# A change to a kernel

A Trainium2 kernel in raw Bass. Each change is traced through the code before it is run; then its result is given, and at the end why.

## The inputs

From the reference program:

~~~python
D_MODEL = 1024
BATCH = 1
SEQ = 512
DEPTH = 2
GRID_W = 64
CTX_LEN = 256
EPS = 1e-6
F32 = jnp.float32
HEAD_DIM = 64
GROUP_W = D_MODEL // 2
D_FF = 256 * ((8 * D_MODEL // 3 + 255) // 256)
N_MOD = 9
NA_HEADS = GROUP_W // HEAD_DIM
NA_WIN_R = 8
NA_WIN_C = 16
NA_QBLK = 16
NA_STRIP = NA_QBLK + NA_WIN_C
SSD_HEADS = GROUP_W // HEAD_DIM
SSD_P = HEAD_DIM
SSD_GROUPS = 2
SSD_STATE = 128
SSD_CONV = 4
SSD_CHUNK = 128
SSD_CONV_CH = GROUP_W + 2 * SSD_GROUPS * SSD_STATE
LRU_W = GROUP_W
LRU_BLOCKS = LRU_W // HEAD_DIM
LRU_BS = LRU_W // LRU_BLOCKS
LRU_CONV = 4
LRU_C = 8.0
DIFF_HEADS = GROUP_W // (2 * HEAD_DIM)
DIFF_QBLK = 128
ROPE_BASE = 10000.0
AB_SPLITS = (GROUP_W, GROUP_W, GROUP_W, GROUP_W, SSD_CONV_CH, 2 * SSD_HEADS)
AB_IN = sum(AB_SPLITS)
CD_SPLITS = (LRU_W, LRU_W, GROUP_W, GROUP_W, GROUP_W)
CD_IN = sum(CD_SPLITS)
kernel_name = 'hybrid_na_ssd_rglru_diffattn_prefix_dit'
~~~

The reference program's inputs, by name, type and shape:

~~~text
x: float32 [1, 512, 1024]
c: float32 [1, 1024]
ctx: float32 [1, 256, 1024]
c_ctx: float32 [1024]
w_mod: float32 [2, 1024, 9216]
b_mod: float32 [2, 9216]
norm_g: float32 [2, 3, 1024]
ffn_w1: float32 [2, 2, 1024, 2816]
ffn_w3: float32 [2, 2, 1024, 2816]
ffn_w2: float32 [2, 2, 2816, 1024]
ab_w_in: float32 [1, 1024, 3088]
ab_w_out: float32 [1, 1024, 1024]
na_q_g: float32 [1, 64]
na_k_g: float32 [1, 64]
na_rpb: float32 [1, 8, 15, 31]
ssd_conv_w: float32 [1, 4, 1024]
ssd_conv_b: float32 [1, 1024]
ssd_dt_bias: float32 [1, 2, 8]
ssd_a_log: float32 [1, 2, 8]
ssd_d: float32 [1, 8]
ssd_norm_g: float32 [1, 512]
cd_w_in: float32 [1, 1024, 2560]
cd_w_out: float32 [1, 1024, 1024]
lru_conv_w: float32 [1, 4, 512]
lru_conv_b: float32 [1, 512]
lru_wa: float32 [1, 2, 8, 64, 64]
lru_ba: float32 [1, 2, 512]
lru_wx: float32 [1, 2, 8, 64, 64]
lru_bx: float32 [1, 2, 512]
lru_lambda: float32 [1, 2, 512]
diff_q_g: float32 [1, 64]
diff_k_g: float32 [1, 64]
diff_lambda: float32 [1, 4, 64]
diff_subln_g: float32 [1, 128]
~~~

## The kernel

This version passes the check below. Parts that the changes do not touch are left out, as marked.

~~~python
from contextlib import ExitStack
import numpy as np
import concourse.bass as bass
import concourse.mybir as mybir
from concourse.alu_op_type import AluOpType as ALU
F32 = mybir.dt.float32
F32R = mybir.dt.float32r
ACT = mybir.ActivationFunctionType
AX = mybir.AxisListType
P = 128
D = 1024
NLAT, NCTX = 512, 256
T = NLAT + NCTX
KC = D // P
DFF = 2816
FC = DFF // P
FH = FC // 2
NMT = 9 * KC
# ... lines 19 to 25 stand in the diff
LSEG = ((0, NLAT, 0),)
HALVES = "tokens in blocks of 128, the even ones in one bank of PSUM and the odd ones in the other"
STRIP0 = (0, 8, 24, 32)
STRIP_OFF = (0, 8, 8, 16)
PE_MINI = (1, 3, 5, 7, 9, 11, 13)
DVE_MINI = (0, 2, 4, 6, 8, 10, 12, 14, 15)
# ... lines 32 to 40 left out
AB_IN_T, AB_OUT_T, CD_IN_T, CD_OUT_T = 24, 8, 20, 8
UP, DOWN = 2 * FH, KC
FFN_T = 2 * (UP + DOWN)
BASE = {}
_t = 0
for _name, _n in (("ffn0", FFN_T), ("ab_in", AB_IN_T), ("ab_out", AB_OUT_T), ("ffn1", FFN_T),
                  ("ffn2", FFN_T), ("cd_in", CD_IN_T), ("cd_out", CD_OUT_T), ("ffn3", FFN_T)):
# ... lines 48 to 60 left out
def build(nc, dr):
    ctx = ExitStack()
    with ctx:
        arena0 = 2048
        def at(name, shape, word, dt=F32):
            return nc.alloc_sbuf_tensor_at(name, shape, dt, offset=arena0 + 4 * word)
# ... lines 67 to 69 left out
        xh = at("xh", [P, KC, TX], w, F32R); w += KC * TX
        XL = w
        xl = at("xl", [P, KC, TX], w, F32R); w += KC * TX
# ... lines 73 to 88 left out
        rstd = at("rstd", [P, T], w); w += T
        con = at("con", [P, NCON], w); w += NCON
        par = at("par", [P, NPAR], w); w += (NPAR + 7) // 8 * 8
        M = at("M", [P, 2 * NMT, 2], w); w += 4 * NMT
        modA = at("modA", [P, 6, KC, 2], w); w += 6 * KC * 2
        modG = at("modG", [P, 6, KC, 2], w); w += 6 * KC * 2
# ... lines 95 to 101 stand in the diff
            return con[:, CCOL[n][0]:CCOL[n][1]]
        def pr(n):
            return par[:, PCOL[n][0]:PCOL[n][1]]
        mini = [at(f"mini{j}", [P, D], XH + j * D) for j in range(2 * KC)]
        gmini = [at(f"gmini{s}", [P, 4, D], H + 4 * D + s * 8 * D) for s in range(2)]
        scb0 = at("scb0", [P, 2, D], MR)
        scb = at("scb", [P, 2, D], SQ)
        g1u, hfu = sq[1], sq[0]
        hxh, hxl = at("hxh", [P, KC, TX], H, F32R), at("hxl", [P, KC, TX], H + KC * TX, F32R)
# ... lines 111 to 116 left out
        vT = at("vT", [P, 4, T], w); w += 4 * T
# ... lines 118 to 122 left out
        vsa = at("vsa", [P, 6, 512], XH + 4 * TX)
        vsb = at("vsb", [P, 4, 512], XL + 4 * TX)
# ... lines 125 to 137 left out
        hsa = at("hsa", [P, 6, 512], XH + 4 * TX)
        hsb = at("hsb", [P, 4, 512], XL + 4 * TX)
# ... lines 140 to 150 left out
        k2 = at("k2", [P, 4, T], w); w += 4 * T
        q2 = at("q2", [P, 4, NLAT], w); w += 4 * NLAT
        LR = w
        vT2 = at("vT2", [P, 4, T], w); w += 4 * T
        vtok = at("vtok", [P, NT, 512], w); w += NT * 512
        xc = at("xc", [P, 4, T], w); w += 4 * T
# ... lines 157 to 162 stand in the diff
                          for q, n in enumerate(("lR", "lA", "lI", "lX")))
        ATT = (TB, XL + 4 * TX)
        pr2 = [[at(f"pb{q}{s}", [P, T], ATT[q] + s * T) for s in range(2)] for q in range(2)]
        wb = [at(f"wb{q}", [P, T], ATT[q] + 2 * T) for q in range(2)]
        wtb = [at(f"wtb{q}", [P, T], ATT[q] + 3 * T) for q in range(2)]
        ovb = [at(f"ovb{s}", [P, 512], TB + s * T) for s in range(2)]
        fw = [FREE]
        def small(name, shape, dt=F32):
            n = 1
            for s_ in shape[1:]:
                n *= s_
            t_ = at(name, shape, fw[0], dt)
            fw[0] += (n + 7) // 8 * 8
            assert fw[0] <= LIMIT, (name, fw[0], LIMIT)
            return t_
        assert FREE <= LIMIT
        wdt, wdh, wdl = small("wdt", [P, P]), small("wdh", [P, P], F32R), small("wdl", [P, P], F32R)
# ... lines 180 to 186 stand in the diff
        B6, B7 = B67[:, 0:512], B67[:, 512:1024]
        def sem(name):
            return ctx.enter_context(nc.semaphore(name))
        par_landed, con_landed, x_landed, out_stored = sem("par_landed"), sem("con_landed"), sem("x_landed"), sem("out_stored")
        raw_landed = [sem("raw_landed0"), sem("raw_landed1")]
        hi_done, lo_done, mm_done = sem("hi_done"), sem("lo_done"), sem("mm_done")
# ... lines 193 to 199 left out
        scb0_landed, scb0_ready, scb_landed, scb_ready = (sem("scb0_landed"), sem("scb0_ready"), sem("scb_landed"),
                                                          sem("scb_ready"))
        sc_ready, eps_set, prep_done = sem("sc_ready"), sem("eps_set"), sem("prep_done")
        sq_done, ssq_acc, norm_sum, act_chain, rstd_ready = (sem("sq_done"), sem("ssq_acc"), sem("norm_sum"),
                                                             sem("act_chain"), sem("rstd_ready"))
        u_scaled, u_hi, u_ready, u_read, u_gate = (sem(n) for n in ("u_scaled", "u_hi", "u_ready", "u_read", "u_gate"))
# ... lines 206 to 212 stand in the diff
        st2 = small("st2", [P, 4, 8])
        hsq, hrs = small("hsq", [P, 3, 16]), small("hrs", [P, 16])
        qg2 = small("qg2", [P, 2])
        fw[0] = FREE
        onq = [at(f"onq{s}", [P, 512], SQ + 2048 + 512 * s) for s in range(2)]
        onq += [small(f"onq{s + 2}", [P, 512]) for s in range(2)]
        junk = small("junk", [P, P])
        wdt_landed, wdt_hi, wdt_lo, dt_mm, dt_copied, dt_turned, dt_abs, dt_exp, dt_set, dve_chain = (
            sem(n) for n in ("wdt_landed", "wdt_hi", "wdt_lo", "dt_mm", "dt_copied", "dt_turned", "dt_abs", "dt_exp", "dt_set", "dve_chain"))
        sql_set, kq_sq, kq_sum, kq_ln, kq_rs, kq_done = (sem(n) for n in ("sql_set", "kq_sq", "kq_sum", "kq_ln", "kq_rs", "kq_done"))
        pad_zero, conv_tap, conv_done, cv_ready = (sem(n) for n in ("pad_zero", "conv_tap", "conv_done", "cv_ready"))
        rb_landed, mask_landed, bm_zero, bm_ready = (sem(n) for n in ("rb_landed", "mask_landed", "bm_zero", "bm_ready"))
        vst_ready = sem("vst_ready")
        vt_done, vs_ready, s_done, nmax_ready, p_ready, pn_ready, tr_done, pt_ready, pv_done, inv_ready = (
            sem(n) for n in ("vt_done", "vs_ready", "s_done", "nmax_ready", "p_ready", "pn_ready", "tr_done", "pt_ready",
                             "pv_done", "inv_ready"))
# ... lines 229 to 244 left out
        CD, CDO = BASE["cd_in"], BASE["cd_out"]
# ... lines 246 to 272 left out
        FIRST_TILE = {1: BASE["ab_in"], 2: BASE["ffn1"], 3: BASE["ffn2"], 4: BASE["cd_in"], 5: BASE["ffn3"]}
        def unnormed(n):
            return (hxh, hxl) if n in (2, 5) else (xh, xl)
# ... lines 276 to 288 left out
        def _(sp):
# ... lines 290 to 327 left out
            load_tiles(AB, AB_IN_T, dr["abin"], KC)
# ... lines 329 to 339 left out
            load_tiles(CD, 2, dr["cdin"], KC)
            sp.wait_ge(psum_free[0], CD // 2)
            sp.wait_ge(psum_free[1], CD // 2)
            sp.dma_start(rope[:], dr["rope"]).then_inc(rope_landed, 16)
            load_tiles(CD + 2, CD_IN_T - 2, dr["cdin"], KC, 2)
# ... lines 345 to 353 left out
        def _(pe):
            def weights_ready(t, slot, n):
                pe.wait_ge(lo_done, t + 1)
                if not (isinstance(n, int) and n == 0):
                    pe.wait_ge(psum_free[slot], n)
            def gemm_step(slot, k, nk, rh, rl, segs):
                W, L = wh[slot][:, k * P:(k + 1) * P], wl[slot][:, k * P:(k + 1) * P]
                if segs is HALVES:
                    def tokens(r, h):
                        return r[:, k, 0:T].rearrange("p (j h t) -> p h j t", h=2, t=P)[:, h]
                    def bank(h):
                        return G[slot][:, 512 * h:512 * h + T // 2].rearrange("p (j t) -> p j t", t=P)
                    for h in range(2):
                        pe.matmul(bank(h), W, tokens(rh, h), start=(k == 0), stop=False)
                    for h in range(2):
                        pe.matmul(bank(h), W, tokens(rl, h), start=False, stop=False)
                    for h in range(2):
                        mm = pe.matmul(bank(h), L, tokens(rh, h), start=False, stop=(k == nk - 1))
                    return mm
                for a, b, _s in segs:
                    pe.matmul(G[slot][:, a:b], W, rh[:, k, a:b], start=(k == 0), stop=False)
                for a, b, _s in segs:
                    pe.matmul(G[slot][:, a:b], W, rl[:, k, a:b], start=False, stop=False)
                for a, b, _s in segs:
                    mm = pe.matmul(G[slot][:, a:b], L, rh[:, k, a:b], start=False, stop=(k == nk - 1))
                return mm
            def gemm(t, slot, n, nk, rh, rl, segs, ready=None):
                weights_ready(t, slot, n)
                for k in range(nk):
                    if ready is not None:
                        ready(k)
                    mm = gemm_step(slot, k, nk, rh, rl, segs)
                mm.then_inc(mm_done, 1)
            def gemm_pair(t, rh, rl, segs, ready):
                for s in range(2):
                    weights_ready(t + s, s, t // 2)
                for k in range(KC):
                    ready(k)
                    for s in range(2):
# ... lines 393 to 398 stand in the diff
                    pe.matmul(NP[:, a:b], cst("ones"), ssq[:, a:b], start=True, stop=False)
                pe.wait_ge(sq_done, 8 * (n + 1))
                for a, b, _s in segs:
                    mm = pe.matmul(NP[:, a:b], cst("ones"), sq[1][:, a:b], start=False, stop=True)
                mm.then_inc(norm_sum, 1)
            def gemm_unnormed(t, n, segs):
                uh, ul = (hxh, hxl) if n in (2, 5) else (xh, xl)
                e = NLAT if segs is SEGS else NLAT // 2
                ns = segs[-1][1]
                for s in range(2):
                    weights_ready(t + s, s, t // 2)
                    for k in range(KC):
# ... lines 411 to 420 left out
                        if k == KC - 1:
                            mm.then_inc(mm_done, 1)
                        elif s == 1 and n in IN_PLACE:
# ... lines 424 to 426 left out
            def ffn(f, n, base, segs):
                gsegs = HALVES if segs is SEGS else segs
                for h in range(2):
                    b = base + h * (UP + DOWN)
                    hb = (2 * f + h) * FH
                    def xn(k):
                        pe.wait_ge(xn_ready, 8 * n + k + 1)
                    def hid(k):
                        pe.wait_ge(h_ready, hb + k + 1)
                    def pair(i):
                        for s in range(2):
                            gemm(i * 2 + (b + s), s, i + b // 2, KC, xh, xl, gsegs)
                    done = 0
                    if h == 0 and n == 0:
                        gemm_pair(b, xh, xl, gsegs, xn)
# ... lines 442 to 449 stand in the diff
                    d = b + UP
                    with pe.Fori(0, DOWN // 2) as i:
                        for s in range(2):
                            gemm(i * 2 + (d + s), s, i + d // 2, FH, hh, hl, gsegs, hid if s == 0 else None)
            def ab_in_pe():
                b = AB
# ... lines 456 to 464 stand in the diff
                        if i:
                            pe.wait_ge(kq_ln, i)
                        for a, e, _s in SEGS:
                            pe.matmul(NP[:, a:e], blkr[:], sqh[:, a:e], start=True, stop=False)
                            mm = pe.matmul(NP[:, a:e], blkr[:], sql[:, a:e], start=False, stop=True)
                        mm.then_inc(kq_sum, 1)
                    if c == 10:
                        pe.wait_ge(wdt_lo, 1)
                        for k in range(KC):
                            wk = slice(16 * k, 16 * k + 16)
                            for W, X in ((wdh, xh), (wdh, xl), (wdl, xh)):
                                for a, e, _s in SEGS:
                                    mm = pe.matmul(B67[0:16, a:e], W[:, wk], X[:, k, a:e], start=(k == 0 and X is xh and W is wdh),
                                                   stop=(k == KC - 1 and W is wdl))
# ... lines 479 to 484 left out
            def na_pe():
# ... lines 486 to 488 left out
                for g in range(10):
# ... lines 490 to 494 left out
                    for c in range(4):
                        src = (vst[g % 2][:, P * c:P * c + P] if g < 8
                               else vT[:, c, NLAT + P * (g - 8):NLAT + P * (g - 7)])
# ... lines 498 to 556 left out
            def ssd_pe():
# ... lines 558 to 636 left out
                for c in range(4):
                    pe.wait_ge(gsq_done, c + 1)
                    for a, e, _s in SEGS:
                        mm = pe.matmul(NP[:, a:e], cst("ones"), sqg[c % 2][:, a:e], start=(c == 0), stop=(c == 3))
                    mm.then_inc(gn_sum, 1)
            def ab_out_pe():
# ... lines 643 to 648 left out
                gemm_pair(ABO, xh, xl, HALVES, ready)
                for c in range(2, AB_OUT_T):
                    gemm(ABO + c, c % 2, (ABO + c) // 2, KC, xh, xl, HALVES)
            def ab_pe():
                ab_in_pe()
                na_pe()
                ssd_pe()
                ab_out_pe()
            def cd_in_pe():
# ... lines 658 to 666 stand in the diff
                                pe.wait_ge(v2_ready, tt - 1)
                            if tt == 0:
                                for s in range(2):
                                    pe.wait_ge(psum_free[s], (CD + 4) // 2)
                            for q in range(4):
                                mm = pe.transpose((B6, B7)[tt % 2][:, P * q:P * q + P], vT2[:, q, P * tt:P * tt + P],
# ... lines 673 to 675 left out
                    if 0 <= i < 8:
                        pe.wait_ge(kq_ln, 8 + i)
                        if i < 4:
                            pe.wait_ge(sql_set, 8 + i + 1)
                            for a, e, _s in SEGS:
# ... lines 681 to 695 left out
            def cd_mid_pe():
# ... lines 697 to 700 left out
                def gates(p_):
# ... lines 702 to 705 left out
                    for d in range(2):
                        for g in range(2):
                            if d:
                                pe.wait_ge(gate_sig, 4 * p_ + 1 + g)
                            for a, e, _s in SEGS:
# ... lines 711 to 713 left out
                def scores(a):
                    qt, h = a // 4, a % 4
                    for s in range(2):
# ... lines 717 to 721 left out
                        for b_, e, _s in SEGS:
# ... lines 723 to 757 left out
            def cd_out_pe():
# ... lines 759 to 763 left out
                gemm_pair(CDO, xh, xl, LSEG, ready)
                for c in range(2, CD_OUT_T):
                    gemm(CDO + c, c % 2, (CDO + c) // 2, KC, xh, xl, LSEG)
# ... lines 767 to 771 left out
            for j in PE_MINI:
                if j == 11:
                    pe.wait_ge(con_landed, 16)
                    norm_sums(0, SEGS)
# ... lines 776 to 780 left out
            ffn(0, 0, BASE["ffn0"], SEGS)
            ab_pe()
            ffn(1, 2, BASE["ffn1"], SEGS)
            ffn(2, 3, BASE["ffn2"], SEGS)
            cd_pe()
            ffn(3, 5, BASE["ffn3"], LSEG)
# ... lines 787 to 795 left out
        def _(act):
# ... lines 797 to 801 left out
            def split_hi(t, slot, n, nk):
                act.wait_ge(raw_landed[slot], n * 16 + 16)
                if not (isinstance(t, int) and t < 2):
                    act.wait_ge(mm_done, t - 1)
                act.activation(wh[slot][:, 0:nk * P], raw[slot][:, 0:nk * P], ACT.Copy).then_inc(hi_done, 1)
# ... lines 807 to 825 left out
            def up(b, hb, look, mods, ns, unnormed_first):
                def pair(i, nk, late=None, late_more=True, now=None, more=True):
                    split_hi(i * 2 + (b + 2), 0, i + (b // 2 + 1), nk)
                    act.wait_ge(mm_done, i * 2 + (b + 1))
# ... lines 830 to 833 left out
                    if late is not None:
                        sum_mod(late, 1, late_more)
                        sum_mod(late, 2, late_more)
                    split_hi(i * 2 + (b + 3), 1, i + (b // 2 + 1), nk)
                    act.wait_ge(psum_free[1], i + (b // 2 + 1))
                    act.activation(hh[:, bass.ds(i, 1), 0:ns].rearrange("p a n -> p (a n)"), hf[:, 0:ns],
                                   ACT.Copy).then_inc(h_hi, 1)
                    if now is not None:
# ... lines 842 to 848 stand in the diff
                if mods is None:
                    with act.Fori(first, FH - 1) as i:
                        pair(i, KC)
                    pair(FH - 1, look)
                    return
                if unnormed_first:
# ... lines 855 to 868 left out
            def square(j, n, chunk, ns):
                if j >= 2:
                    act.wait_ge(ssq_acc, 7 * n + j - 1)
                elif n and j == 0:
                    act.wait_ge(ssq_acc, 7 * n)
                elif n:
                    act.wait_ge(norm_sum, n)
                act.activation(sq[j % 2][:, 0:ns], chunk, ACT.Square).then_inc(sq_done, 1)
            def down(d, look, same, n_sq, ns):
                for i in range(DOWN // 2):
                    for s in range(2):
                        j = 2 * i + s
                        nk = look if i == DOWN // 2 - 1 else same
                        if nk:
                            split_hi(d + j + 2, s, (d + j + 2) // 2, nk)
                        if n_sq is not None:
# ... lines 885 to 892 left out
            def norm(n, segs, between):
                ns = segs[-1][1]
                c0 = (n // 3) * NMT + 3 * KC * (n % 3)
                act.wait_ge(norm_sum, n + 1)
                chain(act.activation(sq[0][:, 0:ns], NP[:, 0:ns], ACT.Ln, bias=eps[:, 0:1], scale=1.0 / D))
                act.activation(rstd[:, 0:ns], sq[0][:, 0:ns], ACT.Exp, scale=-0.5).then_inc(rstd_ready, 1)
                for j in range(KC):
                    act.wait_ge(v_ready, 8 * n + j + 1)
                    if n in IN_PLACE:
                        if j < KC - 1:
                            act.wait_ge(u_read, 7 * IN_PLACE.index(n) + j + 1)
                        else:
                            act.wait_ge(mm_done, FIRST_TILE[n] + 2)
                    elif n and j == 0:
                        act.wait_ge(mm_done, FIRST_TILE[n])
                    for a, b, c in segs:
                        ins = act.activation(xh[:, j, a:b], vn[j % 4][:, a:b], ACT.Identity, bias=M[:, c0 + j, c:c + 1])
                    ins.then_inc(xn_hi, 1)
                    between(j)
            def between_tiles(n):
# ... lines 913 to 918 stand in the diff
                    if j == 0:
                        split_hi(FIRST_TILE[n] + 2, 0, FIRST_TILE[n] // 2 + 1, KC)
                    if j == 3:
                        act.wait_ge(u_gate, LATE_UP.index(n) + 1)
# ... lines 923 to 928 stand in the diff
                    b = base + h * (UP + DOWN)
                    up(b, (2 * f + h) * FH, FH, None if mods is None else mods + 10 * h, ns, f > 0 and h == 0)
                    if h == 0:
                        down(b + UP, KC, FH, None, ns)
                    else:
                        down(b + UP, look, FH, n_sq, ns_sq)
            def ab_in_act():
# ... lines 936 to 944 left out
                def silu_conv(i):
                    act.wait_ge(conv_done, i + 1)
                    for a, e, o in ((0, NLAT, 0), (NLAT, T, 3)):
                        ins = act.activation(cv[:, i, a:e], cb[i % 2][:, a + o:e + o], ACT.Silu,
                                             bias=pr("scb")[:, i:i + 1])
# ... lines 950 to 956 stand in the diff
                        act.activation(wdh[:], wdt[:], ACT.Copy).then_inc(wdt_hi, 1)
                        act.activation(ea[:, 0, :], pr("alog"), ACT.Exp).then_inc(dt_exp, 1)
                    if 4 <= c < 12:
                        i = c - 4
                        act.wait_ge(psum_free[s], t // 2 + 1)
# ... lines 962 to 973 left out
                    if 12 <= c < 20:
                        i = c - 12
                        act.wait_ge(mm_done, t + 1)
# ... lines 977 to 988 left out
                    if c >= 20:
                        act.wait_ge(mm_done, t + 1)
                        act.activation(by_block(zs[:, c - 20, :]), from_banks(G[s], 0, T), ACT.Silu).then_inc(psum_free[s], 1)
            def na_act():
# ... lines 993 to 1014 left out
                def out_hi(p):
                    act.wait_ge(pv_done, p + 1)
                    act.activation(cat_view(xh, p), out_bank(p), ACT.Copy).then_inc(cat_hi, 1)
# ... lines 1018 to 1025 left out
            def ssd_act():
                for q in range(9):
                    act.wait_ge(tk_done, q + 1)
                    dst = xst[:, q, :] if q < 6 else bst[:, 2 * (q - 6):2 * (q - 6) + 2, :].rearrange("p t c -> p (t c)")
                    act.activation(dst, (B6, B7)[q % 2], ACT.Copy).then_inc(tk_ready, 1)
# ... lines 1031 to 1051 left out
                for c in range(4):
                    act.wait_ge(vg_ready, c + 1)
                    act.activation(xh[:, 4 + c, 0:T], vg[c % 2][:], ACT.Copy).then_inc(gcat_hi, 1)
            def cd_in_act():
# ... lines 1056 to 1062 left out
                    act.activation(rstd[:, 0:ns], ssq[:, 0:ns], ACT.Exp, scale=-0.5).then_inc(kq_rs, 1)
                def add_bias(i):
                    act.wait_ge(conv_done, 8 + i + 1)
                    for a, e, o in ((0, NLAT, 0), (NLAT, T, 3)):
                        ins = act.activation(xc[:, i, a:e], cb[i % 2][:, a + o:e + o], ACT.Identity,
                                             bias=pr("lcb")[:, i:i + 1])
# ... lines 1069 to 1075 stand in the diff
                        act.activation(coef[:, 1, :], coef[:, 0, :], ACT.Exp, scale=-1.0).then_inc(coef_exp, 1)
                        act.wait_ge(dl_set, 3)
                        act.activation(dl[:, 2:4], dl[:, 0:2], ACT.Exp).then_inc(dl_exp, 1)
                    if 4 <= c < 7:
                        for tt in (2 * c - 8, 2 * c - 7):
                            act.wait_ge(v2_done, tt + 1)
# ... lines 1082 to 1099 left out
                    if 12 <= c < 16:
                        i = c - 12
                        act.wait_ge(mm_done, t + 1)
# ... lines 1103 to 1111 left out
                    if c >= 16:
                        act.wait_ge(mm_done, t + 1)
                        act.activation(gate[:, c - 16, :], G[s][:, 0:NLAT], ACT.Gelu_apprx_tanh).then_inc(psum_free[s], 1)
            def cd_mid_act():
                act.wait_ge(coef_set, 1)
                def gates(p_):
                    for d in range(2):
                        for g, (dst, bias) in enumerate(((lR, "lba"), (lI, "lbx"))):
# ... lines 1120 to 1122 left out
                            act.activation(dst[d][:], G[g][:, 0:T], ACT.Sigmoid, bias=pr(bias)[:, 4 * d + p_:4 * d + p_ + 1]
# ... lines 1124 to 1135 left out
                def hi(p_):
                    act.wait_ge(lru_o, p_ + 1)
                    act.activation(xh[:, p_, 0:NLAT], hsum[:, p_, :], ACT.Copy).then_inc(lru_hi, 1)
                def att(a):
# ... lines 1140 to 1151 left out
                    if a >= 4:
# ... lines 1153 to 1156 left out
                        act.activation(junk[:], onq[b // 4][:, P * (b % 4):P * (b % 4) + P], ACT.Square,
# ... lines 1158 to 1172 left out
                for qt in range(4):
                    act.wait_ge(ov_ready, qt + 1)
                    act.activation(xh[:, 4:8, P * qt:P * qt + P], ovb[qt % 2][:].rearrange("p (h t) -> p h t", h=4), ACT.Copy
# ... lines 1176 to 1183 left out
            split_hi(0, 0, 0, KC)
            split_hi(1, 1, 0, KC)
            act.wait_ge(eps_set, 1)
            norm(0, SEGS, lambda j: None)
# ... lines 1188 to 1190 left out
            norm(1, SEGS, between_tiles(1))
# ... lines 1192 to 1195 left out
            norm(2, SEGS, between_up(2, SEGS))
            load_mods(20)
            ffn(1, BASE["ffn1"], KC, 3, 20, T, T)
            norm(3, SEGS, between_up(3, SEGS))
            ffn(2, BASE["ffn2"], KC, 4, None, T, T)
            norm(4, SEGS, between_tiles(4))
# ... lines 1202 to 1204 left out
            norm(5, LSEG, between_up(5, LSEG))
            ffn(3, BASE["ffn3"], 0, None, None, NLAT, NLAT)
        @block.vector
        def _(dve):
# ... lines 1209 to 1213 left out
            def split_lo(t, slot, nk):
                dve.wait_ge(hi_done, t + 1)
                dve.tensor_tensor(wl[slot][:, 0:nk * P], raw[slot][:, 0:nk * P],
                                  wh[slot][:, 0:nk * P].bitcast(F32), ALU.subtract).then_inc(lo_done, 1)
# ... lines 1218 to 1231 left out
            def up(b, hb, look, mods, ns, unnormed_first):
                first = int(unnormed_first)
                def pair(i, nk):
                    dots = mods is not None and (first or nk == KC)
                    split_lo(i * 2 + (b + 2), 0, nk)
                    if dots:
                        dot_mod(i + (mods - first), 0, mods < 20)
                    dve.wait_ge(mm_done, i * 2 + (b + 2))
# ... lines 1240 to 1247 left out
                    split_lo(i * 2 + (b + 3), 1, nk)
# ... lines 1249 to 1251 left out
                    hs = [t_[:, bass.ds(i, 1), 0:ns].rearrange("p a n -> p (a n)") for t_ in (hl, hh)]
                    dve.tensor_tensor(hs[0], hf[:, 0:ns], hs[1].bitcast(F32), ALU.subtract).then_inc(h_ready, 1)
                    if dots:
                        dot_mod(i + (mods - first), 2, mods < 20)
                if b == 0:
                    for i in range(4):
# ... lines 1258 to 1264 stand in the diff
                with dve.Fori(4 if b == 0 else first, FH - 1) as i:
                    pair(i, KC)
# ... lines 1267 to 1273 stand in the diff
            def scale_gate(n, segs):
                scale_bank(0, n, segs[-1][1], g1u).then_inc(u_gate, 1)
                split_lo(FIRST_TILE[n] + 2, 0, KC)
            def scale_hidden(n, segs):
                chain(scale_bank(1, n, segs[-1][1], hfu))
                dve.wait_ge(psum_free[0], FIRST_TILE[n] // 2 + 1)
# ... lines 1280 to 1293 stand in the diff
                        t = d + 2 * i + s
                        dve.wait_ge(mm_done, t + 1)
                        j = 2 * i + s
                        for a, b, c in segs:
                            if segs is SEGS and c == 0:
                                for h in range(2):
# ... lines 1300 to 1302 left out
                            elif segs is SEGS:
# ... lines 1304 to 1310 left out
                        if nn is not None:
# ... lines 1312 to 1318 left out
                        if nk:
                            split_lo(t + 2, s, nk)
                        if nn is not None:
# ... lines 1322 to 1360 left out
            def norm(n, segs, between):
                ns = segs[-1][1]
                c0 = (n // 3) * NMT + 3 * KC * (n % 3)
                def rest(j):
                    dve.wait_ge(v_ready, 8 * n + j + 1)
                    dve.wait_ge(xn_hi, 8 * n + j + 1)
                    for a, b, c in segs:
                        ins = dve.scalar_tensor_tensor(xl[:, j, a:b], vn[j % 4][:, a:b], M[:, c0 + j, c:c + 1],
                                                       xh[:, j, a:b].bitcast(F32), ALU.add, ALU.subtract)
                    ins.then_inc(xn_ready, 1)
                dve.wait_ge(rstd_ready, n + 1)
                for j in range(KC):
                    if j >= 4:
                        dve.wait_ge(xn_ready, 8 * n + j - 3)
                    for a, b, c in segs:
                        ins = dve.scalar_tensor_tensor(vn[j % 4][:, a:b], x[:, j, a:b], modA[:, n, j, c:c + 1], rstd[:, a:b],
                                                       ALU.mult, ALU.mult)
                    ins.then_inc(v_ready, 1)
# ... lines 1379 to 1385 stand in the diff
                    b = base + h * (UP + DOWN)
                    up(b, (2 * f + h) * FH, FH, None if mods is None else mods + 10 * h, segs[-1][1], f > 0 and h == 0)
                    if h == 1 and nn is not None:
                        prep(nn)
                    down(b + UP, KC if h == 0 else look, FH, n, segs, nn if h == 1 else None)
            def log1p_exp(e, den, s_, s2, p_):
# ... lines 1392 to 1399 left out
            def ab_in_dve():
                dve.wait_ge(con_landed, 16)
                chain(dve.tensor_scalar(qg8[:, 1:2], pr("naqg"), HD ** -0.5, None, ALU.mult))
                chain(dve.tensor_copy(qg8[:, 0:1], pr("nakg")))
                def kq_norm(i):
                    dve.wait_ge(kq_rs, i + 1)
                    dve.scalar_tensor_tensor(kq[:, i, :], kq[:, i, :], qg8[:, i // 4:i // 4 + 1], rstd[:],
                                             ALU.mult, ALU.mult).then_inc(kq_done, 1)
                def conv(i):
# ... lines 1409 to 1412 left out
                    src, dst = pad[i % 2], cb[i % 2]
                    for k in range(4):
                        tap = pr("scw")[:, 4 * i + k:4 * i + k + 1]
                        if k == 0:
                            ins = dve.tensor_scalar(dst[:], src[:, 0:771], tap, None, ALU.mult)
                        else:
                            ins = dve.scalar_tensor_tensor(dst[:], src[:, k:k + 771], tap, dst[:], ALU.mult, ALU.add)
                        if k < 3:
# ... lines 1421 to 1427 stand in the diff
                        dve.tensor_copy(dtT[:], B67[0:16, 0:T]).then_inc(dt_copied, 1)
                    if 5 <= c < 13:
                        i = c - 5
                        dve.wait_ge(kq_sq, 2 * i + 2)
                        dve.tensor_tensor(sql[:], sq[i % 2][:], sqh[:].bitcast(F32), ALU.subtract).then_inc(sql_set, 1)
# ... lines 1433 to 1441 stand in the diff
                                            G[s][:, 0:NLAT].rearrange("p (r n c) -> p n r c", n=4, c=16))
                            dve.tensor_copy(dst[:, NLAT:T], G[s][:, NLAT:T]).then_inc(psum_free[s], 1)
                    split_lo(t + 2, s, KC)
                    if c == 3:
                        dve.wait_ge(wdt_hi, 1)
                        dve.tensor_tensor(wdl[:], wdt[:], wdh[:].bitcast(F32), ALU.subtract).then_inc(wdt_lo, 1)
# ... lines 1448 to 1468 left out
            def na_dve():
# ... lines 1470 to 1473 left out
                for g in range(8):
                    if g >= 2:
                        dve.wait_ge(vt_done, g - 1)
                    dve.tensor_copy(vst[g % 2][:].rearrange("p (c r w) -> p c r w", c=4, w=32),
                                    vT[:, :, 256 * (g % 2):256 * (g % 2) + 256].rearrange("p c (r w) -> p c r w", w=GRID_W)[
# ... lines 1479 to 1503 left out
                def out_lo(p):
                    dve.wait_ge(cat_hi, p + 1)
                    dve.tensor_tensor(cat_view(xl, p), out_bank(p), cat_view(xh, p).bitcast(F32), ALU.subtract
# ... lines 1507 to 1515 left out
            def ssd_dve():
# ... lines 1517 to 1577 left out
                for c in range(5):
# ... lines 1579 to 1584 left out
                    if c >= 1:
                        dve.wait_ge(gcat_hi, c)
                        dve.tensor_tensor(xl[:, 3 + c, 0:T], vg[(c - 1) % 2][:], xh[:, 3 + c, 0:T].bitcast(F32), ALU.subtract
                                          ).then_inc(ssd_cat, 1)
            def cd_in_dve():
# ... lines 1590 to 1603 left out
                def rotate(i):
# ... lines 1605 to 1608 left out
                    dve.tensor_tensor(t2b[:], (B6, B7)[i % 2], rope[:, 1, :], ALU.mult).then_inc(t2_set, 1)
# ... lines 1610 to 1612 left out
                    dve.tensor_tensor(ap, t1b[i % 2][:], t2b[:], ALU.add).then_inc(rope_done, 1)
                def conv(i):
                    t = CD + 12 + i
# ... lines 1616 to 1618 left out
                    src, dst = pad[i % 2], cb[i % 2]
                    for k in range(4):
                        tap = pr("lcw")[:, 4 * i + k:4 * i + k + 1]
                        if k == 0:
                            ins = dve.tensor_scalar(dst[:], src[:, 0:771], tap, None, ALU.mult)
                        else:
                            ins = dve.scalar_tensor_tensor(dst[:], src[:, k:k + 771], tap, dst[:], ALU.mult, ALU.add)
                        if k < 3:
# ... lines 1627 to 1633 stand in the diff
                        dve.wait_ge(kq_sq, 16 + 2 * i + 2)
# ... lines 1635 to 1643 stand in the diff
                            dve.tensor_copy(q2[:, c - 8, :], G[s][:, 0:NLAT]).then_inc(psum_free[s], 1)
                    split_lo(t + 2, s, KC)
                    if c == 3:
                        dve.wait_ge(coef_exp, 1)
                        log1p_exp(coef[:, 1, :], coef[:, 2, :], coef[:, 3, :], coef[:, 4, :], coef[:, 6, :])
                        chain(dve.tensor_scalar(coef[:, 5, :], coef[:, 5, :], 0.0, None, ALU.max))
# ... lines 1650 to 1665 left out
            def cd_mid_dve():
# ... lines 1667 to 1694 left out
                def lo(p_):
                    dve.wait_ge(lru_hi, p_ + 1)
                    dve.tensor_tensor(xl[:, p_, 0:NLAT], hsum[:, p_, :], xh[:, p_, 0:NLAT].bitcast(F32), ALU.subtract
# ... lines 1698 to 1741 left out
                for qt in range(5):
# ... lines 1743 to 1747 left out
                    if qt:
                        q = qt - 1
                        dve.wait_ge(oq_hi, qt)
                        dve.tensor_tensor(xl[:, 4:8, P * q:P * q + P], ovb[q % 2][:].rearrange("p (h t) -> p h t", h=4),
                                          xh[:, 4:8, P * q:P * q + P].bitcast(F32), ALU.subtract).then_inc(cd_cat2, 1)
            dve.memset(eps[:], EPS).then_inc(eps_set, 1)
            dve.wait_ge(scb0_ready, 1)
            for q, j in enumerate(DVE_MINI):
# ... lines 1756 to 1760 left out
                if q in (6, 7):
                    split_lo(q - 6, q - 6, KC)
            dve.wait_ge(par_landed, 16)
            dve.wait_ge(mini_mm, 1)
            dve.wait_ge(mini_dot, 2 * len(DVE_MINI))
            pairs = G[0][:, 0:4 * KC].rearrange("p (t s) -> p t s", s=2)
            for js, src in ((slice(1, 14, 2), pairs), (slice(0, 15, 2), M), (slice(15, 16), M)):
                n_ = len(range(16)[js])
# ... lines 1769 to 1795 stand in the diff
            def add_squares(n, ns):
                for j in range(KC - 1):
                    pool.wait_ge(sq_done, 8 * n + j + 1)
                    if j == 0:
                        pool.tensor_copy(ssq[:, 0:ns], sq[0][:, 0:ns]).then_inc(ssq_acc, 1)
                    else:
# ... lines 1802 to 1975 left out
~~~

## The check

Each version is built for the chip and then run in the instruction-level simulator with its race detector on. The run must end, and the outputs must be finite and agree with the reference within bounds. A version can fail by a data race, a semaphore race, a deadlock, NaN or inf, wrong values, a read of memory that it has not written, or a refusal by the build. The simulator fills memory that was never written with NaN and refuses most reads of bytes that still belong to an earlier tile.

## Change 1, to the kernel above

~~~diff
--- before.py
+++ after.py
@@ -19,7 +19,7 @@
 EPS = 1e-6
 HD = 64
 NT = T // P
-TX = T + 2
+TX = T + 16
 LT = NLAT // P
 GRID_W, ROWS = 64, 8
 SEGS = ((0, NLAT, 0), (NLAT, T, 1))
@@ -95,7 +95,8 @@
         sc = at("sc", [P, KC, 2], w); w += 2 * KC
         blkr = at("blkr", [P, P], w, F32R); w += P
         eps = at("eps", [P, 1], w); w += 8
-        pb = at("pb", [P, 2, 2], w); w += 8
+        few = at("few", [P, 8], w); w += 8
+        pb, qg8 = few[:, 0:4].rearrange("p (s c) -> p s c", s=2), few[:, 4:6]
         FREE = w
         LIMIT = (229368 - arena0) // 4
         def cst(n):
@@ -157,6 +158,7 @@
         gate = at("gate", [P, 4, NLAT], w); w += 4 * NLAT
         hsum = at("hsum", [P, 4, NLAT], w); w += 4 * NLAT
         rope = at("rope", [P, 2, NLAT], w); w += 2 * NLAT
+        t2b = at("t2b", [P, NLAT], w); w += NLAT
         assert w <= MR + 3 * D
         lruw = at("lruw", [P, 16, P], SQ)
         lR, lA, lI, lX = ([at(f"{n}{d}", [P, T], (LR, XH + 4 * TX)[d] + q * T) for d in range(2)]
@@ -180,7 +182,6 @@
         TH = [P, NT, 16]
         dtu, dte, dts, dt2, dtp, dt, dA, ea = (small(n, TH) for n in ("dtu", "dte", "dts", "dt2", "dtp", "dt", "dA", "ea"))
         acs, tm, dend, cdec = (small(n, TH) for n in ("acs", "tm", "dend", "cdec"))
-        qg8 = small("qg8", [P, 2])
         G = [ctx.enter_context(nc.psum_tensor(f"G{s}", [P, 1024], F32)) for s in range(2)]
         NP = ctx.enter_context(nc.psum_tensor("NP", [P, 1024], F32))
         B67 = ctx.enter_context(nc.psum_tensor("B67", [P, 1024], F32))
@@ -206,7 +207,6 @@
         v_ready, xn_hi, xn_ready = sem("v_ready"), sem("xn_hi"), sem("xn_ready")
         fw[0] = FREE
         t1b = [small(f"t1b{s}", [P, NLAT]) for s in range(2)]
-        t2b = small("t2b", [P, NLAT])
         coef = small("coef", [P, 8, 8])
         dl = small("dl", [P, 8])
         dg = small("dg", [P, 4])
@@ -393,6 +393,19 @@
                         mm = gemm_step(s, k, KC, rh, rl, segs)
                         if k == KC - 1:
                             mm.then_inc(mm_done, 1)
+            def gemm_staggered(t, segs, n, lag=3):
+                gsegs = HALVES if segs is SEGS else segs
+                for i in range(KC + lag):
+                    for s, k in ((0, i), (1, i - lag)):
+                        if not 0 <= k < KC:
+                            continue
+                        if k == 0:
+                            weights_ready(t + s, s, t // 2)
+                        if s == 0:
+                            pe.wait_ge(xn_ready, 8 * n + k + 1)
+                        mm = gemm_step(s, k, KC, xh, xl, gsegs)
+                        if k == KC - 1:
+                            mm.then_inc(mm_done, 1)
             def norm_sums(n, segs):
                 pe.wait_ge(ssq_acc, 7 * (n + 1))
                 for a, b, _s in segs:
@@ -442,8 +455,7 @@
                         done = 1
                     elif h == 0:
                         gemm_unnormed(b, n, segs)
-                        gemm(b + 2, 0, b // 2 + 1, KC, xh, xl, gsegs, xn)
-                        gemm(b + 3, 1, b // 2 + 1, KC, xh, xl, gsegs)
+                        gemm_staggered(b + 2, segs, n)
                         done = 2
                     with pe.Fori(done, FH) as i:
                         pair(i)
@@ -456,9 +468,10 @@
                 for c in range(AB_IN_T):
                     if c == 0:
                         gemm_unnormed(b, 1, SEGS)
-                    if c >= 2:
-                        gemm(b + c, c % 2, (b + c) // 2, KC, xh, xl, SEGS if 8 <= c < 12 else HALVES,
-                             (lambda k: pe.wait_ge(xn_ready, 8 + k + 1)) if c == 2 else None)
+                    if c == 2:
+                        gemm_staggered(b + 2, SEGS, 1)
+                    if c >= 4:
+                        gemm(b + c, c % 2, (b + c) // 2, KC, xh, xl, SEGS if 8 <= c < 12 else HALVES)
                     i = c - 5
                     if 0 <= i < 8:
                         pe.wait_ge(sql_set, i + 1)
@@ -658,9 +671,10 @@
                 for c in range(CD_IN_T):
                     if c == 0:
                         gemm_unnormed(CD, 4, SEGS)
-                    if c >= 2:
-                        gemm(CD + c, c % 2, (CD + c) // 2, KC, xh, xl, LSEG if 8 <= c < 12 or c >= 16 else HALVES,
-                             (lambda k: pe.wait_ge(xn_ready, 32 + k + 1)) if c == 2 else None)
+                    if c == 2:
+                        gemm_staggered(CD + 2, SEGS, 4)
+                    if c >= 4:
+                        gemm(CD + c, c % 2, (CD + c) // 2, KC, xh, xl, LSEG if 8 <= c < 12 or c >= 16 else HALVES)
                     if 4 <= c < 7:
                         for tt in (2 * c - 8, 2 * c - 7):
                             if tt >= 2:
@@ -842,7 +856,6 @@
                         sum_mod(now, 0, more)
                 first = 0
                 if unnormed_first:
-                    split_hi(b + 3, 1, b // 2 + 1, KC)
                     act.wait_ge(psum_free[1], b // 2 + 1)
                     act.activation(hh[:, 0, 0:ns], hfu[:, 0:ns], ACT.Copy).then_inc(h_hi, 1)
                     first = 1
@@ -913,6 +926,8 @@
                 def between(j):
                     if j == 0:
                         split_hi(FIRST_TILE[n] + 2, 0, FIRST_TILE[n] // 2 + 1, KC)
+                    if j == 4:
+                        split_hi(FIRST_TILE[n] + 3, 1, FIRST_TILE[n] // 2 + 1, KC)
                 return between
             def between_up(n, segs):
                 def between(j):
@@ -923,6 +938,8 @@
                         for a, b, c in segs:
                             ins = act.activation(g1u[:, a:b], g1u[:, a:b], ACT.Silu, bias=pb[:, 0, c:c + 1])
                         ins.then_inc(psum_free[0], 1)
+                    if j == 4:
+                        split_hi(FIRST_TILE[n] + 3, 1, FIRST_TILE[n] // 2 + 1, KC)
                 return between
             def ffn(f, base, look, n_sq, mods, ns, ns_sq):
                 for h in range(2):
@@ -950,7 +967,7 @@
                     ins.then_inc(cv_ready, 1)
                 for c in range(AB_IN_T):
                     t, s = AB + c, c % 2
-                    if c:
+                    if c >= 2:
                         split_hi(t + 2, s, (t + 2) // 2, KC)
                     if c == 3:
                         act.wait_ge(wdt_landed, 16)
@@ -1069,7 +1086,7 @@
                     ins.then_inc(cv_ready, 1)
                 for c in range(CD_IN_T):
                     t, s = CD + c, c % 2
-                    if c:
+                    if c >= 2:
                         split_hi(t + 2, s, (t + 2) // 2, KC)
                     if c == 2:
                         act.wait_ge(dl_set, 1)
@@ -1258,7 +1275,6 @@
                         pair(i, KC)
                         gate_dots(i)
                 if unnormed_first:
-                    split_lo(b + 3, 1, KC)
                     dve.wait_ge(h_hi, hb + 1)
                     dve.tensor_tensor(hl[:, 0, 0:ns], hfu[:, 0:ns], hh[:, 0, 0:ns].bitcast(F32), ALU.subtract
                                       ).then_inc(h_ready, 1)
@@ -1267,7 +1283,7 @@
                 pair(FH - 1, look)
             def scale_bank(s, n, ns, out):
                 dve.wait_ge(mm_done, FIRST_TILE[n] + s + 1)
-                dve.tensor_copy(pb[:, s, :], G[s][:, T:TX])
+                dve.tensor_copy(pb[:, s, :], G[s][:, T:T + 2])
                 for src, a, b in late_tokens(G[s], ns):
                     ins = dve.tensor_tensor(out[:, a:b], src, rstd[:, a:b], ALU.mult)
                 return ins
@@ -1280,14 +1296,14 @@
                 for a, b, c in segs:
                     ins = dve.scalar_tensor_tensor(hfu[:, a:b], hfu[:, a:b], pb[:, 1, c:c + 1], g1u[:, a:b], ALU.add, ALU.mult)
                 ins.then_inc(psum_free[1], 1)
+                split_lo(FIRST_TILE[n] + 3, 1, KC)
             def scale_tile(c, n, out):
                 ins = scale_bank(c, n, T, out)
                 ins.then_inc(psum_free[c], 1)
                 dve.wait_ge(psum_free[c], FIRST_TILE[n] // 2 + 1)
                 for a, b, q in SEGS:
                     dve.tensor_scalar(out[:, a:b], out[:, a:b], pb[:, c, q:q + 1], None, ALU.add)
-                if c == 0:
-                    split_lo(FIRST_TILE[n] + 2, 0, KC)
+                split_lo(FIRST_TILE[n] + 2 + c, c, KC)
             def down(d, look, same, n, segs, nn=None):
                 for i in range(DOWN // 2):
                     for s in range(2):
@@ -1379,7 +1395,9 @@
                     if j >= 1:
                         rest(j - 1)
                     if j == 1:
-                        between()
+                        between(0)
+                    if j == 5:
+                        between(1)
                 rest(KC - 1)
             def ffn(f, n, base, look, mods, segs, nn=None):
                 for h in range(2):
@@ -1421,7 +1439,7 @@
                             ins.then_inc(conv_tap, 1)
                             dve.wait_ge(conv_tap, 3 * i + k + 1)
                     ins.then_inc(conv_done, 1)
-                for c in range(1, AB_IN_T):
+                for c in range(2, AB_IN_T):
                     t, s = AB + c, c % 2
                     if c == 11:
                         dve.wait_ge(dt_mm, 1)
@@ -1433,9 +1451,7 @@
                     if c < 12:
                         dve.wait_ge(mm_done, t + 1)
                         dst = vT[:, c, :] if c < 4 else kq[:, c - 4, :]
-                        if c < 2:
-                            scale_tile(c, 1, dst)
-                        elif c < 8:
+                        if c < 8:
                             dve.tensor_copy(by_block(dst), from_banks(G[s], 0, T)).then_inc(psum_free[s], 1)
                         else:
                             dve.tensor_copy(dst[:, 0:NLAT].rearrange("p (n r c) -> p n r c", n=4, c=16),
@@ -1627,7 +1643,7 @@
                             ins.then_inc(conv_tap, 1)
                             dve.wait_ge(conv_tap, 24 + 3 * i + k + 1)
                     ins.then_inc(conv_done, 1)
-                for c in range(1, CD_IN_T):
+                for c in range(2, CD_IN_T):
                     t, s = CD + c, c % 2
                     if 5 <= c < 9:
                         i = c - 5
@@ -1635,9 +1651,7 @@
                         dve.tensor_tensor(sql[:], sq[i % 2][:], sqh[:].bitcast(F32), ALU.subtract).then_inc(sql_set, 1)
                     if c < 12:
                         dve.wait_ge(mm_done, t + 1)
-                        if c < 2:
-                            scale_tile(c, 4, vT2[:, c, :])
-                        elif c < 8:
+                        if c < 8:
                             dve.tensor_copy(by_block(vT2[:, c, :] if c < 4 else k2[:, c - 4, :]), from_banks(G[s], 0, T)
                                             ).then_inc(psum_free[s], 1)
                         else:
@@ -1769,27 +1783,24 @@
                 chain(dve.tensor_tensor(M[:, js, :], src[:, js, :], pr("bmod")[:, js].unsqueeze(2).to_broadcast([P, n_, 2]),
                                         ALU.add))
             prep(0)
-            norm(0, SEGS, lambda: None)
+            norm(0, SEGS, lambda s: None)
             ffn(0, 0, BASE["ffn0"], KC, 0, SEGS, 1)
-            norm(1, SEGS, lambda: scale_tile(0, 1, vT[:, 0, :]))
+            norm(1, SEGS, lambda s: scale_tile(s, 1, vT[:, s, :]))
             ab_in_dve()
             na_dve()
             ssd_dve()
             prep(2)
             down(ABO, KC, KC, 1, SEGS, 2)
-            norm(2, SEGS, lambda: scale_gate(2, SEGS))
-            scale_hidden(2, SEGS)
+            norm(2, SEGS, lambda s: (scale_gate, scale_hidden)[s](2, SEGS))
             ffn(1, 2, BASE["ffn1"], KC, 20, SEGS, 3)
-            norm(3, SEGS, lambda: scale_gate(3, SEGS))
-            scale_hidden(3, SEGS)
+            norm(3, SEGS, lambda s: (scale_gate, scale_hidden)[s](3, SEGS))
             ffn(2, 3, BASE["ffn2"], KC, None, SEGS, 4)
-            norm(4, SEGS, lambda: scale_tile(0, 4, vT2[:, 0, :]))
+            norm(4, SEGS, lambda s: scale_tile(s, 4, vT2[:, s, :]))
             cd_in_dve()
             cd_mid_dve()
             prep(5)
             down(CDO, KC, KC, 4, LSEG, 5)
-            norm(5, LSEG, lambda: scale_gate(5, LSEG))
-            scale_hidden(5, LSEG)
+            norm(5, LSEG, lambda s: (scale_gate, scale_hidden)[s](5, LSEG))
             ffn(3, 5, BASE["ffn3"], 0, None, LSEG)
         @block.gpsimd
         def _(pool):
~~~

### Trace

1. The hunks in order.
- `TX` goes from 770 to 784: pitch of `xh`, `xl`, `hxh`, `hxl`.
- `pb` and `qg8` become views of `few`; `t2b` moves into the CD area; `qg8` and `t2b` leave the `small` groups.
- `gemm_staggered` is added on PE and replaces tiles b+2 and b+3 in ffn, ab_in and cd_in.
- ACT: `split_hi` of tile FIRST+3 moves to `between` at j == 4; the old copies in `up` and at c == 1 go.
- DVE: `split_lo` of FIRST+3 moves into `scale_hidden` and `scale_tile`; the loops start at c = 2; `norm` calls `between(0)` at j == 1 and `between(1)` at j == 5.
- `scale_bank` copies `T:T+2`.

2. Layout. `xh` and `xl` each take 8·784 = 6272 words. `mini` spans 16384 words from XH, and two splits take 12544. If H follows them, the minis enter H by 3840 words, under the `4 * D` = 4096 where `gmini` starts. `hxh` plus `hxl` need 12544 words against hidden tiles of 2·11·768 = 16896. `vsa` and `hsa` need 3072 words after `4 * TX`, where 3136 remain. The layout lines between are left out.

3. CD area. k2 3072, q2 2048, vT2, vtok and xc 3072 each, gate 2048, hsum 2048, rope 1024 and t2b 512 add to 19968 words. If the area starts at H and MR follows the hidden tiles, the bound `MR + 3 * D` is 16896 + 3072 = 19968, an exact fit. The `assert` would guard it; the start of the area is not printed.

4. Free area. FREE rises by 224 words. The first printed group is 3·128 + 12·96 = 1536 words once `qg8` leaves. The `t1b` group loses 512. The absolute total cannot be formed; the removals point the right way.

5. Views. `few[:, 0:4]` split into s and c gives `pb[:, s, c:c+1]`, one word per partition. `qg8` is words 4 and 5, written by the two `chain` instructions of `ab_in_dve` before `kq_norm` reads them. Pointer scalars at SBUF are legal for DVE and ACT. The two views share no byte.

6. Does the wider `TX` break a narrow operand? The printed user, the copy into `pb`, takes two source words. The result columns 768 to 783 lie in the second bank of `G[s]` (words 512 to 1023). Lines 411 to 420 and the body of `prep` are left out, so whether PE streams columns T+2 to T+15 is not shown. Were it so, XH was covered by `mini` and H by hidden data, and the simulator refuses most reads of bytes that still belong to an earlier tile.

7. Tile sequence on ACT. For AB, `norm(1)` emits tile AB+2 at j = 0 and AB+3 at j = 4. The loop then emits t+2 for c = 2, which is AB+4. Previously c = 1 emitted AB+3. For ffn, `up` has `first = 1`, so the next pair is b+4 and b+5. `hi_done` therefore still counts tiles in order. DVE matches: `scale_tile(1, ...)` splits FIRST+3, and the loop from c = 2 continues at FIRST+4; `scale_hidden` does the same for ffn.

8. `psum_free[1]`. `scale_tile(1)` increments it once and waits for FIRST/2+1; the removed c = 1 branch called the same function. `scale_hidden` increments it once as before. `weights_ready(t + s, s, t // 2)` with t = FIRST+2 asks for FIRST/2+1. All printed bases are even. The count agrees.

9. Can the four queues lock? PE finishes both unnormed tiles, raising `mm_done` to FIRST+2, then enters the stagger. At i = 0 to 2 it needs `lo_done` FIRST+3 (DVE j = 1) and `xn_ready` 8n+1 to 8n+3. At i = 3 it runs (0,3), then (1,0), which needs `lo_done` FIRST+4. DVE reaches that at j = 5 after `rest(4)`, needing `xn_hi` 8n+5, `hi_done` FIRST+4 and `mm_done` FIRST+2. ACT emits `xh` j = 4, then `split_hi`, which waits for `mm_done` ≥ FIRST+2. None of these waits on a staggered matmul.

10. The gated variant. DVE raises `u_gate` at j = 1; ACT waits for it at j = 3 and increments `psum_free[0]`; DVE at j = 5 waits for FIRST/2+1 there. ACT reaches j = 3 on `v_ready` 8n+4, already given. ACT at j = 7 waits for `v_ready` 8n+8 and, if `n in IN_PLACE`, for `mm_done` FIRST+2. No cycle.

11. Last trips. At i = 7 PE runs (0,7), increments `mm_done`, then (1,4). At i = 8, 9 and 10 it runs k = 5, 6 and 7 of slot 1 and increments again. Slot 1 has no `xn_ready` wait, but slot 0 waited for the same k three trips earlier on the same queue. `mm_done` still rises FIRST+3, then FIRST+4. The groups open together use `G[0]` and `G[1]`, different banks, so their `start` flags clear nothing of each other; the Trainium skill's PSUM page limits that clearing to the bank written.

12. Layout of results. `gemm_staggered` gives HALVES for SEGS and LSEG for the last block. AB and CD tiles 2 and 3 are read by `from_banks`, as HALVES demands.

13. Early write of `hfu`, which is `sq[0]`, at j = 5. ACT's `Ln` writes `sq[0]` and `Exp` reads it, raising `rstd_ready`, which DVE awaits. The next reader is ACT's copy to `hh`, after `psum_free[1]`; the next `square` is later still. Does `vn` share these bytes? Its definition is left out, so no fault is shown. `vT[:, 1, :]` and `vT2[:, 1, :]` are written after `mm_done` FIRST+2, when every matmul on the old hidden data has finished.

14. Weight buffers. `wh[1]` is rewritten after `mm_done` ≥ FIRST+2, so tile FIRST+1 is finished. `wl[1]` follows `hi_done` FIRST+4, which carries that wait. The raw load of CD+3 follows rope on SP, which waits for `psum_free` CD//2, a pre-CD value. `raw[1]` was released by the split of FIRST+1.

15. Weighing. Every printed count and order survives; the open points are unprinted layout and `TX` uses. The riskiest new access is the interleaved slot-1 matmul on `wh[1]` and `G[1]`, closed by `weights_ready(t + s, s, t // 2)`. The forecast is a pass.

Verdict before the run: it passes the check (chance of passing: 77 in 100).

### Result

The version failed with a data race.

~~~text
RaceCondition: Single-core race (core 0)
WRITE(junk_214) without proper synchronization with prior op READ(dl_204) which is DVE instruction #1588, but this WRITE is only synchronized with DVE instructions through #1586.
Prior Instruction I-13445 : DVE TensorScalarPtr wait:S[inv_ready]>=47 out=[dt.float32@st2_206_set+30:[[32, 128], [1, 1]]] in=[dt.float32@st2_206_set+29:[[32, 128], [1, 1]], dt.float32@dl_204_set+5:[[8, 128], [1, 1]], dt.float32@st2_206_set+26:[[32, 128], [1, 1]]] op0=AluOpType.mult reverse0=False op1=AluOpType.mult reverse1=False apply_transpose=False is_tensor_scalar_addr=False is_scalar_tensor_tensor=True is_tensor_tensor_scan=False negate_second_output=False  update:S[inv_ready]++1
Current Instruction I-10201 : ACT Activation wait:S[on_done]>=1 out=[dt.float32@junk_214_set:[[128, 128], [1, 128]], dt.float32@hsq_207_set:[[48, 128], [1, 1]]] in=[dt.float32@onq0_210_set:[[512, 128], [1, 128]], 0, 1, 0] func=ActivationFunctionType.Square  update:S[ss_ready]++1
~~~

## Trying a fix

The message says that ACT's `Square` writes `junk` while DVE instruction #1588 reads `dl` at word 5; ACT is ordered only through #1586. The two tiles now share bytes. Counted from `FREE`, `t1b` takes 1024 words. `t2b` used to hold 1024 to 1535, under `junk` at 1024 to 1151. With the line `t2b = small("t2b", [P, NLAT])` removed, `coef` starts at 1024, `dl` at 1088, `dg` at 1096, `st2` at 1104 and `hsq` at 1136, so `junk` covers the first four and 16 words of `hsq`. A wait alone would leave live values overwritten. A repair must give `junk` words of its own. Allocating it after `qg2`, at 1208 to 1335, does that without moving the other tiles; `onq` 2 and 3 end at 1024, inside `t1b`.

~~~diff
--- before.py
+++ after.py
@@ -214,8 +214,8 @@
         hsq, hrs = small("hsq", [P, 3, 16]), small("hrs", [P, 16])
         qg2 = small("qg2", [P, 2])
+        junk = small("junk", [P, P])
         fw[0] = FREE
         onq = [at(f"onq{s}", [P, 512], SQ + 2048 + 512 * s) for s in range(2)]
         onq += [small(f"onq{s + 2}", [P, 512]) for s in range(2)]
-        junk = small("junk", [P, P])
         wdt_landed, wdt_hi, wdt_lo, dt_mm, dt_copied, dt_turned, dt_abs, dt_exp, dt_set, dve_chain = (
             sem(n) for n in ("wdt_landed", "wdt_hi", "wdt_lo", "dt_mm", "dt_copied", "dt_turned", "dt_abs", "dt_exp", "dt_set", "dve_chain"))
~~~

`junk` no longer meets `coef`, `dl`, `dg`, `st2` or `hsq`. The group ends at 1336 words, below the 1536 of the first group, so `LIMIT` should hold. The new bytes lie over `acs` and `tm`, whose use likely ends with the SSD part, long before this write. The remaining risk is a left-out `small` call after `junk`, which would slide down by 128 words onto `coef`, or a later fault that this race hid. Chance of passing: 86 in 100.

The patched version passed the check.

The run confirms that the check passes with `junk` allocated after `qg2`; the patched version was not run on a chip. The patch cures the fault: `junk` at 1208 to 1335 meets no tile of the `t1b` group, and no order is added or part of the change given up. It costs 128 more words in that group. That no left-out `small` call follows, and that `acs` and `tm` are finished by then, were guesses at left-out lines.

## Why change 1 failed

Tiles that are live together need disjoint bytes. The code's own arithmetic decides which tiles share bytes: `small` hands out words from `fw[0]`, and each `fw[0] = FREE` starts a group on the same bytes. Before the change `t2b` kept `coef` and all after it clear of `junk`; the order after the last read of `t2b` likely came through the rope chain. A chip could be harmed too: the Trainium skill's overview page calls unsynced access to the same memory by two engines a real hazard. The run stopped at the race, so wrong values were not shown.

The trace in hindsight. Step 4 went wrong. Its count "The `t1b` group loses 512" is right, but from it the step concluded that "the removals point the right way", treating removal as a question of space alone. It never asked which tiles slide down, or which later group after `fw[0] = FREE` shares those words. The printed lines from `t1b` to `qg2`, then `onq` and `junk = small("junk", [P, P])`, give every offset from `FREE`, so the overlap could be found by adding them. The printed Square into `junk` invited that check.

Step 3 added up the new home of `t2b` without looking at the hole it left. Step 15's "Every printed count and order survives" is therefore false, and so is its claim that the open points are unprinted layout and `TX` uses, since the overlap stands in printed lines. The staggered matmuls, the split order and the semaphore counts of steps 7 to 11 recount correctly, and the message touches none of them.

To carry over. When a tile leaves, joins or changes size in a bump-allocated group whose base is reused by other groups, recompute the offset of every later tile in it and compare it with the tiles of each overlaid group that is live at the same time.
